# A change to a kernel

A Trainium2 kernel in raw Bass. Each change is traced through the code before it is run; then its result is given, and at the end why.

## The inputs

From the reference program:

~~~python
D_MODEL = 1024
BATCH = 1
SEQ = 256
DEPTH = 2
DEC_BATCH = 8
DEC_SEQ = 8
PAST_LEN = 2048
PAGE_SIZE = 128
BRANCH_W = D_MODEL
N_BRANCH = 3
D_FF = ((8 * D_MODEL // 3 + 127) // 128) * 128
CHUNK = 128
EPS = 1e-6
RET_HEADS = 8
RET_DK = BRANCH_W // RET_HEADS
RET_DV = BRANCH_W // RET_HEADS
RET_GN_EPS = 1e-5
ROPE_BASE = 10000.0
SSM_HEADDIM = 64
SSM_HEADS = BRANCH_W // SSM_HEADDIM
SSM_GROUPS = 2
SSM_STATE = 128
CONV_W = 4
CONV_DIM = BRANCH_W + 2 * SSM_GROUPS * SSM_STATE
RWKV_HEADDIM = 64
RWKV_HEADS = BRANCH_W // RWKV_HEADDIM
LORA_W = 64
LORA_A = 64
LORA_G = 128
RWKV_PROJ = 3 * BRANCH_W + LORA_W + LORA_A + LORA_G
RWKV_GN_EPS = 64e-5
N_MEM = 256
X_HEADS = 4
X_HEAD_DIM = D_MODEL // X_HEADS
RET_PROJ = 4 * BRANCH_W
SSM_PROJ = BRANCH_W + CONV_DIM + SSM_HEADS
GATE_PROJ = N_BRANCH * D_MODEL
PROJ = RET_PROJ + SSM_PROJ + RWKV_PROJ + GATE_PROJ
PROJ_SPLITS = [RET_PROJ, RET_PROJ + SSM_PROJ, RET_PROJ + SSM_PROJ + RWKV_PROJ]
~~~

The reference program's inputs, by name, type and shape:

~~~text
x_prompt: float32 [1, 256, 1024]
x_sample: float32 [8, 8, 1024]
mem_prompt: float32 [1, 256, 1024]
state_ret: float32 [2, 8, 8, 128, 128]
state_ssm: float32 [2, 8, 16, 64, 128]
state_conv: float32 [2, 8, 3, 1536]
state_rwkv: float32 [2, 8, 16, 64, 64]
state_shift: float32 [2, 8, 1, 3328]
cache_mem_k: float32 [2, 8, 256, 4, 256]
cache_mem_v: float32 [2, 8, 256, 4, 256]
ffa_norm: float32 [2, 1024]
ffa_w1: float32 [2, 1024, 2816]
ffa_w3: float32 [2, 1024, 2816]
ffa_w2: float32 [2, 2816, 1024]
mix_norm: float32 [2, 1024]
w_in: float32 [2, 1024, 13072]
ssm_conv_w: float32 [2, 4, 1536]
ssm_conv_b: float32 [2, 1536]
ssm_dt_bias: float32 [2, 16]
ssm_a_log: float32 [2, 16]
ssm_d: float32 [2, 16]
ssm_norm: float32 [2, 1024]
rwkv_mu: float32 [2, 3328]
rwkv_w0: float32 [2, 1024]
rwkv_w_w2: float32 [2, 64, 1024]
rwkv_a0: float32 [2, 1024]
rwkv_w_a2: float32 [2, 64, 1024]
rwkv_w_g2: float32 [2, 128, 1024]
rwkv_k_k: float32 [2, 1024]
rwkv_k_a: float32 [2, 1024]
rwkv_r_k: float32 [2, 16, 64]
rwkv_lnx_g: float32 [2, 1024]
rwkv_lnx_b: float32 [2, 1024]
w_branch: float32 [2, 3, 1024, 1024]
w_out: float32 [2, 1024, 1024]
xattn_norm: float32 [2, 1024]
mem_norm: float32 [2, 1024]
xattn_wq: float32 [2, 1024, 1024]
xattn_wk: float32 [2, 1024, 1024]
xattn_wv: float32 [2, 1024, 1024]
xattn_wo: float32 [2, 1024, 1024]
ffb_norm: float32 [2, 1024]
ffb_w1: float32 [2, 1024, 2816]
ffb_w3: float32 [2, 1024, 2816]
ffb_w2: float32 [2, 2816, 1024]
final_norm: float32 [1024]
~~~

## The kernel

This version passes the check below. Parts that the changes do not touch are left out, as marked.

~~~python
from contextlib import ExitStack, nullcontext
import math
import numpy as np
import concourse.bass as bass
from concourse import mybir
from concourse.alu_op_type import AluOpType as ALU
F32, F32R = mybir.dt.float32, mybir.dt.float32r
ACT = mybir.ActivationFunctionType
AX_X = mybir.AxisListType.X
P = 128
D = 1024
KT = D // P
L = 2
# ... lines 14 to 18 left out
EPS, RET_EPS, RWKV_EPS = 1e-6, 1e-5, 64e-5
# ... lines 20 to 29 left out
RING = 4
CW = 3 + TP + NS * (3 + SL)
_at = 0
PF = {}
# ... lines 34 to 44 left out
BASE = {}
_n = 0
for _s, _c in SEGS:
    BASE[_s] = _n
    _n += _c
CHUNKS = _n
RAW = ("pad", "pad2", "pad3")
AHEAD = 2
SPLIT = []
# ... lines 54 to 57 left out
FILLS = {"fill_rwkv": 0, "fill_ssd": 20}
FILLED = 40
STAGES = 2
RANK = {_p: _i for _i, _p in enumerate(SPLIT)}
AW = 34952
# ... lines 63 to 65 left out
XSCALE = float(D // NX) ** -0.5
gate_base = {"ffa13": 0, "ffa2": 0, "ffb13": FT, "ffb2": FT}
# ... lines 68 to 83 stand in the diff
    first = -two((s // 2 == t // 2) & (s % 2 == 0) & (t % 2 == 1))
    for pre, own in (("", s >= 0), ("s_", same)):
# ... lines 86 to 123 left out
CONST = {}
_n = 0
_tables = constants()
for _k, _v in _tables.items():
# ... lines 128 to 139 stand in the diff
        return self.hits
class Engine:
    def __init__(self, eng, own):
        self.eng, self.own, self.n = eng, own, 0
    def __call__(self, ins):
        self.n += 1
        ins.then_inc(self.own, 1)
        self.eng.wait_ge(self.own, self.n)
    def mark(self, ins, marks, name):
        value = marks.hit(name)
        ins.then_inc(marks.sem, 1)
        self.eng.wait_ge(marks.sem, value)
    def wait(self, marks, name):
        self.eng.wait_ge(marks.sem, marks.value[name])
    def restart(self):
        self.eng.sem_clear(self.own)
        self.n = 0
NORMS = ["ffa", "mix", "mem", "xattn", "ffb"]
# ... lines 158 to 160 left out
PARTS = range(4)
# ... lines 162 to 266 left out
def build(nc, ins, outs):
    with ExitStack() as ctx:
        def sem(name):
            return ctx.enter_context(nc.semaphore(name))
        ring = ctx.enter_context(nc.sbuf_tensor("ring", [P, RING, D], F32))
        w_high = ctx.enter_context(nc.sbuf_tensor("w_high", [P, AHEAD, D], F32R))
# ... lines 273 to 277 left out
        const = ctx.enter_context(nc.sbuf_tensor("const", [P, NCONST], F32))
# ... lines 279 to 285 left out
        gp = ctx.enter_context(nc.psum_tensor("gemm_banks", [P, RING, 512], F32))
# ... lines 287 to 294 left out
        class Region:
            def __init__(self, at=0, end=AW):
                self.at, self.end = at, end
# ... lines 298 to 311 left out
        def PR(name, i=0, parts=P):
            a, _ = PF[name]
            if isinstance(i, int):
                return par[0:parts, a + i:a + i + 1]
            return par[0:parts, bass.ds(i + a, 1)]
# ... lines 317 to 332 left out
        nroot, ninv = R(T), R(T)
# ... lines 334 to 361 left out
        S = split(flat(mixed)[:, 24 * T:24 * T + KT * C64], KT, C64)
# ... lines 363 to 408 left out
        seg, sco = R(2, 4, P), R(2, 4, P)
# ... lines 410 to 434 left out
        qm23 = R(2, 8, C64)
        otk = R(2, 2 * P)
# ... lines 437 to 451 stand in the diff
                ("shift_stored", 1), ("x_stored", 1), ("x_back", 1), ("ssd_stored", 1), ("ssd_back", 1), ("z_back", 1), ("vg_back", 1), ("gates_back", 2), ("stored", SAVES)]}
        def arrived(eng, layer, name, count=None):
# ... lines 454 to 466 stand in the diff
        n_add = marks("squares_added", ["mix", "mem", "xattn", "ffb", "next"])
        n_root = marks("norm_roots", NORMS)
        n_full = marks("normed", [(t, part) for t in NORMS for part in PARTS])
        high_here = marks("high_parts", [(t, part) for t in PAIRS for part in PARTS])
        low_here = marks("low_parts", [(t, part) for t in PAIRS for part in PARTS])
# ... lines 472 to 475 left out
        rw = {e: marks(f"rwkv_{n}", rwkv_steps(e)) for e, n in (("P", "products"), ("V", "vector"), ("A", "copies"))}
# ... lines 477 to 482 left out
        cv_a = marks("conv_silu", list(range(CB)))
        ss = {e: marks(f"ssd_{n}", ssd_steps(e)) for e, n in (("P", "products"), ("V", "vector"), ("A", "scalar"))}
# ... lines 485 to 492 stand in the diff
                for d in range(step):
                    if d == at_:
                        work(i, c)
                    if whole or start + c + AHEAD + d in RANK:
                        split_chunk(i, unit, start + c + AHEAD + d)
# ... lines 498 to 502 left out
            for c in range(max(n, 0) * unit, count, step):
                turn(0, c, False)
        def gate_bank(c):
            return gp[:, 1 + c % 3, 0:T]
        def fill_bank(seg, c):
# ... lines 508 to 523 stand in the diff
                n = src.shape[-1]
                sp.dma_start(ring[:, slot, 0:n], src[layer, at]).then_inc(w_here[slot], 16)
# ... lines 526 to 532 stand in the diff
                    src, at0 = (ins["w2"], at2) if name in ("ffa2", "ffb2") else (ins["w"], at8)
                    b = BASE[name]
                    if name in RAW:
                        for c in range(b, b + count):
                            sp.wait_ge(chunk_done, c - RING + 1)
                            sp.sem_inc(w_here[c % RING], 16)
                        continue
# ... lines 540 to 547 stand in the diff
                        load(layer, (b + done) % RING, src, at0 + done, b + done - RING + 1)
                        if filled[0][1] == b + done - RING:
                            store(*filled.pop(0))
# ... lines 551 to 557 left out
                    if src is ins["w2"]:
                        at2 += count
                    else:
# ... lines 561 to 575 stand in the diff
                pool.dma_start(dst, src).then_inc(dma["stored"][0], 16)
                return 1
# ... lines 578 to 584 stand in the diff
                for c in range(AHEAD):
                    weights(0, RING, BASE[seg] + c)
# ... lines 587 to 593 stand in the diff
                pool.wait_ge(psum_free, evacuated["ffa2"])
                first_weights("rwkv")
                pool.memset(bd, 0.0).then_inc(blocks_zeroed, 1)
                pool.wait_ge(n_full.sem, n_full.value[("mix", PARTS[-1])])
                pool.dma_start(lora_w, ins["lora"][l]).then_inc(dma["lora_here"][0], 16)
                pool.dma_start(outs["x"], x).then_inc(dma["x_stored"][0], 16)
                fill("rwkv", AHEAD, RT // 2)
                arrived(pool, l, "x_stored")
                pool.dma_start(conv_s, ins["conv"][l]).then_inc(dma["conv_here"][0], 16)
                fill("rwkv", RT // 2, RT)
                fill("fill_rwkv", 0, AHEAD + 2)
                pool.wait_ge(pre_v.sem, pre_v.value["mixed"])
                pool.dma_start(outs["shift"][l], sh_out).then_inc(dma["shift_stored"][0], 16)
                fill("fill_rwkv", AHEAD + 2, PREP_FILLS + AHEAD)
                for c in range(NCH):
                    for g in GROUPS:
                        pool.wait_ge(rw["V"].sem, rw["V"].value[(c, "done", g)])
                    for b in (2 * c, 2 * c + 1):
                        pool.dma_start(sample_state(b), ins["rwkv"][l, b]).then_inc(dma["rwkv_states_here"][0], 16)
                pool.wait_ge(rw["A"].sem, rw["A"].value[(NCH - 1, "scaled", GROUPS[-1])])
                n += save(outs["p_rwkv"][l], S)
                fill("fill_rwkv", PREP_FILLS + AHEAD, 19)
                pool.wait_ge(rw["V"].sem, rw["V"].value[("updated", KT - 1)])
# ... lines 617 to 621 left out
                pool.sem_inc(rw_saved, 1)
                fill("ssm", AHEAD, 1 + CB)
                fill("fill_ssd", 0, AHEAD)
                for s in range(STAGES):
                    pool.wait_ge(fill_stored[s], 16 * (KT // STAGES))
                pool.wait_ge(hn_v.sem, hn_v.value[("rw", "done")])
                pool.dma_start(z, outs["fill"][:, 0:KT]).then_inc(dma["z_back"][0], 16)
                for b in SAMPLES:
                    pool.dma_start(ssS[:, b], ins["ssm"][l, b]).then_inc(dma["ssd_states_here"][0], 16)
                pool.wait_ge(cv_first.sem, cv_first.value[CB - 1])
# ... lines 632 to 636 left out
                pool.wait_ge(ss["V"].sem, ss["V"].value[(1, "state")])
# ... lines 638 to 651 left out
                pool.wait_ge(rt["V"].sem, rt["V"].value[(1, 1, "out")])
                n += save(outs["p_ret"][l], Sp)
                for j in range(4):
                    if j == 1:
                        for s in range(STAGES):
                            pool.wait_ge(fill_stored[s], 16 * (FILLED // STAGES))
                        pool.wait_ge(hn_v.sem, hn_v.value[("ret", "done")])
                        pool.dma_start(gates[2], outs["fill"][:, 4 * KT:5 * KT]).then_inc(dma["gates_back"][0], 16)
                        arrived(pool, l, "ssd_stored")
                        arrived(pool, l, "x_stored")
                        pool.dma_start(rb_back, outs["ssd"]).then_inc(dma["ssd_back"][0], 16)
                    pool.wait_ge(rt["V"].sem, rt["V"].value[("update", j)])
                    for b in (j, j + 4):
                        n += save(outs["s_ret"][l, b], Sr[:, b])
                pool.dma_start(gates[1], outs["fill"][:, 3 * KT:4 * KT]).then_inc(dma["gates_back"][0], 16)
                arrived(pool, l, "stored", n)
                pool.dma_start(x, outs["x"]).then_inc(dma["x_back"][0], 16)
                pool.dma_start(mem, ins["mem"]).then_inc(dma["mem_here"][0], 16)
                def load_k(b):
                    pool.dma_start(kc[b], ins["kc"][l, b]).then_inc(dma[f"k_here{b}"][0], 16)
                def load_v(b):
                    pool.dma_start(vc[b], ins["vc"][l, b]).then_inc(dma[f"v_here{b}"][0], 16)
                pool.wait_ge(psum_free, evacuated["rwkv_out"])
# ... lines 675 to 678 left out
                pool.wait_ge(psum_free, evacuated["memk"])
                n += save(outs["mk"][l], kT)
                pool.wait_ge(psum_free, evacuated["memv"])
                n += save(outs["mv"][l], vf)
                pool.wait_ge(low_here.sem, low_here.value[("xattn", PARTS[-1])])
# ... lines 684 to 686 left out
                pool.wait_ge(at["P"].sem, at["P"].value[("v", 1)])
                load_k(3)
                load_v(3)
                pool.wait_ge(psum_free, evacuated["xq"])
                load_k(4)
                load_v(4)
                for b in (6, 7):
                    pool.wait_ge(at["P"].sem, at["P"].value[("s", 2 * NX + b - 6)])
                    load_k(b)
                for b in (5, 6, 7):
                    pool.wait_ge(at["P"].sem, at["P"].value[("o", 2 * NX + b - 5)])
# ... lines 698 to 707 stand in the diff
            def projection(seg, n=T, tag=None):
                b, count = BASE[seg], dict(SEGS)[seg]
                def chunk(s, c, first):
                    pe.wait_ge(weights_high, c + (RANK[b] + 1))
                    pe.wait_ge(psum_free, c + (b + 1))
                    slot, dst = (RANK[b] + s) % AHEAD, gp[:, s, 0:n]
                    w = lambda k: slice(k * P, (k + 1) * P)
                    if first is True and tag:
                        for k in range(KT):
                            if k % 2 == 0:
                                need(high_here, (tag, k // 2))
                            mm(dst, w_high[:, slot, w(k)], in_high[:, k, 0:n], start=(k == 0), stop=False)
                        pe.wait_ge(weights_split, c + (RANK[b] + 1))
# ... lines 721 to 726 left out
                        ins_.then_inc(high_used, 1)
                        ins_ = mm(dst, w_low[:, slot, w(KT - 1)], in_high[:, KT - 1, 0:n], start=False, stop=True)
                    else:
# ... lines 730 to 732 left out
                        pe.wait_ge(weights_split, c + (RANK[b] + 1))
                        for k in range(KT):
                            ins_ = mm(dst, w_low[:, slot, w(k)], in_high[:, k, 0:n], start=False, stop=(k == KT - 1))
                            if k == 0:
                                ins_.then_inc(high_used, 1)
                    ins_.then_inc(chunk_done, 3 if seg == "rwkv" and first == "last" else 1)
# ... lines 739 to 751 left out
            def square_sums(seg, sq):
                need(n_add, ADDED[seg])
                mm(mp[:, 0, 0:T], K("ones"), sq[:, 0], start=True, stop=False)
                pe.wait_ge(squared, SQUARED[seg] + KT)
                ins_ = mm(mp[:, 0, 0:T], K("ones"), sq[:, KT - 1], start=False, stop=True)
                if seg == "ffb2":
# ... lines 758 to 764 stand in the diff
                    pe.wait_ge(weights_high, RANK[pos] + 1)
                    if seg == "fill_ssd" or c >= PREP_FILLS:
                        pe.wait_ge(psum_free, RING + pos)
                    elif c < 2:
                        pe.wait_ge(psum_free, RING + BASE["rwkv"] + RT - 2)
                    else:
                        pe.wait_ge(psum_free, RING + pos - 1)
                    slot, dst = RANK[pos] % AHEAD, fill_bank(seg, c)
                    for k in range(KT):
                        w = slice(k * P, (k + 1) * P)
                        mm(dst, w_high[:, slot, w], in_high[:, k], start=(k == 0), stop=False)
                        mm(dst, w_high[:, slot, w], in_low[:, k], start=False, stop=False)
                    pe.wait_ge(weights_split, RANK[pos] + 1)
                    for k in range(KT):
                        w = slice(k * P, (k + 1) * P)
                        ins_ = mm(dst, w_low[:, slot, w], in_high[:, k], start=False, stop=(k == KT - 1))
                        if k == 0:
                            ins_.then_inc(high_used, 1)
                    ins_.then_inc(chunk_done, 1)
                filled[seg] += count
            def fill_evacuated(seg):
                pe.wait_ge(psum_free, RING + BASE[seg] + filled[seg])
            def second_ff(seg):
                b, g0 = BASE[seg], gate_base[seg]
                for c in range(FT):
                    pe.wait_ge(weights_high, RANK[b] + c + 1)
                    slot = (RANK[b] + c) % AHEAD
                    here = [(j, *divmod(c * KT + j, FT)) for j in range(KT)]
                    for j, i, k in here:
                        if i == 0:
                            pe.wait_ge(acts_low, g0 + k + 1)
                        if k == 0 and i >= RING:
                            pe.wait_ge(psum_free, RING + b + 2 * (i - RING + 1))
                        dst, w = gp[:, i % RING, 0:T], slice(j * P, (j + 1) * P)
                        mm(dst, w_high[:, slot, w], act_high[:, k], start=(k == 0), stop=False)
                        mm(dst, w_high[:, slot, w], act_low[:, k], start=False, stop=False)
                    pe.wait_ge(weights_split, RANK[b] + c + 1)
                    for j, i, k in here:
                        dst, w = gp[:, i % RING, 0:T], slice(j * P, (j + 1) * P)
                        ins_ = mm(dst, w_low[:, slot, w], act_high[:, k], start=False, stop=(k == FT - 1))
                        if j == 0:
                            ins_.then_inc(high_used, 1)
                    ins_.then_inc(chunk_done, 3 if c == FT - 1 and seg == "ffa2" else 1)
# ... lines 808 to 811 left out
            def need(m, name):
                pe.wait_ge(m.sem, m.value[name])
# ... lines 814 to 836 left out
            def gate_chunks(start, end):
                for c in range(start, end):
                    pos = BASE["gates"] + c
                    pe.wait_ge(weights_high, RANK[pos] + 1)
                    pe.wait_ge(psum_free, RING + (pos - 2 if c >= 3 else BASE["gates"]))
                    slot, dst = RANK[pos] % AHEAD, gate_bank(c)
                    for k in range(KT):
                        w = slice(k * P, (k + 1) * P)
                        mm(dst, w_high[:, slot, w], in_high[:, k], start=(k == 0), stop=False)
                        mm(dst, w_high[:, slot, w], in_low[:, k], start=False, stop=False)
                    pe.wait_ge(weights_split, RANK[pos] + 1)
                    for k in range(KT):
                        w = slice(k * P, (k + 1) * P)
                        ins_ = mm(dst, w_low[:, slot, w], in_high[:, k], start=False, stop=(k == KT - 1))
                        if k == 0:
                            ins_.then_inc(high_used, 1)
                    ins_.then_inc(chunk_done, 1)
# ... lines 854 to 1196 left out
            def attention():
# ... lines 1198 to 1253 left out
                                              tile_position=(0, 32 * hd_), skip_group_check=True)
                    hit(ins_, M, (name, u))
# ... lines 1256 to 1268 stand in the diff
                projection("ssm")
                pe.wait_ge(psum_free, evacuated["ssm"])
                pe.sem_inc(chunk_done, 3)
# ... lines 1272 to 1285 left out
                projection("xo", tag="xo")
                square_sums("xo", nsq)
# ... lines 1288 to 1297 stand in the diff
            def rsqrt(root, sums_, inv, m, name):
                A_(f(root, sums_, ACT.Ln, bias=K("eps")[:, 0:1], scale=1.0 / D))
                A_.mark(f(inv, root, ACT.Exp, scale=-0.5), m, name)
            def weights(i, unit, pos):
                s, slot = pos % RING, RANK[pos] % AHEAD
# ... lines 1303 to 1312 stand in the diff
                if tag != "ffa":
                    act_.wait_ge(chunk_done, BASE[PAIRS[tag]])
                for part in PARTS:
                    if full is not None:
                        need(full, (tag, part))
# ... lines 1318 to 1324 stand in the diff
                    need(n_sum, tag)
                rsqrt(nroot, mp[:, 0, 0:T], ninv, n_root, tag)
            def square(seg, sq, i, evacuations):
                act_.wait_ge(psum_free, RING + BASE[seg] + evacuations)
                f(sq[:, i], x[:, i], ACT.Square).then_inc(squared, 1)
# ... lines 1330 to 1333 left out
            def silus(seg):
                b, g0 = BASE[seg], gate_base[seg]
                def silu(i, c):
                    act_.wait_ge(chunk_done, i * RING + (b + c + 1))
                    f(sil[:, c // 2 % 2, :], gp[:, c % RING, 0:T], ACT.Silu).then_inc(gated, 1)
                    weights(i, RING, b + c + AHEAD)
                    weights(i, RING, b + c + AHEAD + 1)
                    act_.wait_ge(psum_free, i * RING + (RING + b + c + 2))
                    f(act_high[:, i * 2 + c // 2, :], act[:, i * 2 + c // 2, :], ACT.Copy).then_inc(acts_high, 1)
                n = 2 * FT // RING - 1
                with act_.Fori(0, n) as i:
                    for c in range(0, RING, 2):
                        silu(i, c)
                for c in range(n * RING, 2 * FT, 2):
# ... lines 1348 to 1353 stand in the diff
                    for i in range(KT):
# ... lines 1355 to 1362 stand in the diff
                    act_.wait_ge(chunk_done, pos + 1)
                    if i >= STAGES:
                        act_.wait_ge(fill_stored[i % STAGES], 16 * (i // STAGES))
                    f(stage[:, i % STAGES], fill_bank(seg, c), ACT.Copy).then_inc(psum_free, 1)
                    weights(0, RING, pos + AHEAD)
                filled[seg] += count
            def rwkv_columns():
# ... lines 1370 to 1377 left out
                def keys(i):
                    act_.wait_ge(psum_free, RING + b + 3 + i)
# ... lines 1380 to 1382 left out
                for c in range(RT):
                    if c == 2:
                        act_.wait_ge(psum_free, RING + b + 2)
# ... lines 1386 to 1561 left out
            def retention():
                V, A, M = rt["V"], rt["A"], rt["P"]
                arrived(act_, layer, "vg_back")
                act_.wait_ge(psum_free, evacuated["ret"])
# ... lines 1566 to 1579 left out
            def attention():
                V, A, M = at["V"], at["A"], at["P"]
                for name, u in att_steps("A"):
# ... lines 1583 to 1592 left out
                    if name == "t":
                        need(M, ("t", u))
                        if u >= 2:
# ... lines 1596 to 1610 stand in the diff
                rwkv()
                ssm_columns()
# ... lines 1613 to 1632 left out
                act_.wait_ge(psum_free, evacuated["rwkv_out"])
# ... lines 1634 to 1647 left out
                arrived(act_, layer, "stored", SAVES)
                squares("xo", nsq)
# ... lines 1650 to 1665 stand in the diff
                dve.wait_ge(m.sem, m.value[name])
            def scale_all(dst, src, gain, inv, marked=None, m=None):
                for k in range(KT):
                    ins_ = stt(dst[:, k, :], src[:, k, :], PR(gain, k), inv, ALU.mult, ALU.mult)
                    if m is not None and k == KT - 1:
                        V_.mark(ins_, m, marked)
                    elif m is not None:
                        V_(ins_)
                return ins_
# ... lines 1675 to 1681 stand in the diff
                    weights(0, RING, BASE[seg] + c)
            def low_parts(tag, src):
                for part in PARTS:
                    g = slice(2 * part, 2 * part + 2)
# ... lines 1686 to 1694 left out
            def evacuate(seg, body, step=1, count=None, start=0, split_chunk=weights):
# ... lines 1696 to 1698 left out
                def work(i, c):
                    dve.wait_ge(chunk_done, i * RING + (b + c + step))
# ... lines 1701 to 1710 left out
            def gated_product(seg):
                b, g0 = BASE[seg], gate_base[seg]
                def product(i, c):
                    j = c // 2 % 2
                    weights(i, RING, b + c + AHEAD)
                    dve.wait_ge(chunk_done, i * RING + (b + c + 2))
                    dve.wait_ge(gated, i * 2 + (g0 + c // 2 + 1))
                    a = act[:, i * 2 + c // 2, :]
                    tt(a, sil[:, j], gp[:, (c + 1) % RING, 0:T], ALU.mult).then_inc(psum_free, 2)
                    weights(i, RING, b + c + AHEAD + 1)
                    dve.wait_ge(acts_high, i * 2 + (g0 + c // 2 + 1))
                    tt(act_low[:, i * 2 + c // 2, :], a, act_high[:, i * 2 + c // 2, :].bitcast(F32), ALU.subtract).then_inc(acts_low, 1)
# ... lines 1723 to 2179 left out
            def attention():
                V, A, M = at["V"], at["A"], at["P"]
                for name, u in att_steps("V"):
# ... lines 2183 to 2200 left out
                    if name == "o" and kind == "s":
                        need(M, ("turn", u))
                        t0_ = TP + 32 * (a // 4)
                        for d in range(2):
# ... lines 2205 to 2217 stand in the diff
                weights(0, RING, BASE["ffa13"])
                low_parts("ffa", h)
                weights(0, RING, BASE["ffa13"] + 1)
# ... lines 2221 to 2226 stand in the diff
                arrived(dve, layer, "shift_here")
                V_(tt(sh_in, sh_in, each(par[:, PF["mu"][0]:PF["mu"][0] + RT], NS), ALU.mult))
# ... lines 2229 to 2231 left out
                dve.wait_ge(psum_free, evacuated["ssm"])
                dve.sem_inc(psum_free, 3)
                ssd()
                dve.wait_ge(weights_split, RANK[BASE["ret"]] + AHEAD)
# ... lines 2236 to 2259 left out
                evacuate_squared("xo", nsq)
                normed("ffb", x, h, ninv)
# ... lines 2262 to 2271 stand in the diff
def _untile(a):
    *lead, p, k, n = a.shape
# ... lines 2274 to 2277 left out
def kernel(**inputs):
# ... lines 2279 to 2299 left out
        src = {"final_norm": lambda: np.tile(g["final_norm"][None], (L, 1)),
               "ssm_d": lambda: np.repeat(g["ssm_d"], 64, axis=1),
               "conv_w": lambda: g["ssm_conv_w"].reshape(L, -1), "conv_b": lambda: g["ssm_conv_b"]}
# ... lines 2303 to 2330 left out
    ins = {k[3:]: nc.dram_tensor(k, v.shape, F32, kind="ExternalInput").ap() for k, v in arrays.items()}
    outs = {k: nc.dram_tensor("out_" + k, v, F32, kind="ExternalOutput").ap() for k, v in shapes.items()}
# ... lines 2333 to 2347 left out
    return tuple(np.ascontiguousarray(r) for r in res)
~~~

## The check

Each version is built for the chip and then run in the instruction-level simulator with its race detector on. The run must end, and the outputs must be finite and agree with the reference within bounds. A version can fail by a data race, a semaphore race, a deadlock, NaN or inf, wrong values, a read of memory that it has not written, or a refusal by the build. The simulator fills memory that was never written with NaN and refuses most reads of bytes that still belong to an earlier tile. The race detector takes semaphore waits and drains, with what follows from them, as order. Queue order serves between TensorE's matmuls and transposes, except in the row-tile case below; on another engine it does not order a compute instruction's write after an earlier compute instruction's read, whatever the distance. It also counts as data races, when nothing orders them, two engines on one PSUM bank and 32-partition quadrant, reads included; two matmuls from different row tiles of one tiling mode into one bank and quadrant; and two Pool instructions in which different Q7 cores both read or both write the same 16 partitions, the cores being counted from each operand's start partition. A wait on an engine's compute instruction covers its earlier compute instructions. Most reads of SBUF or PSUM bytes last written under another tensor's name are refused, padding included.

## Change 1, to the kernel above

~~~diff
--- before.py
+++ after.py
@@ -68,16 +68,16 @@
 def constants():
     c = {}
     i = np.arange(P)
+    c["ones"] = np.ones((P, P))
+    c["eps"] = np.tile([[EPS, RET_EPS, RWKV_EPS, 10 * np.log(2)]], (P, 1))
     c["ident"] = np.eye(P)
     c["ident2"] = np.concatenate([np.eye(64), np.eye(64)])
-    c["ones"] = np.ones((P, P))
     c["bones"] = np.kron(np.eye(2), np.ones((64, 64)))
     pos = np.concatenate([np.arange(TP), np.tile(PAST + np.arange(SL), NS)]).astype(np.float32)
     fr = np.float32(10000.0) ** (-np.arange(64, dtype=np.float32) / np.float32(64))
     ang = (pos[None, :] * fr[:, None].astype(np.float32)).astype(np.float32)
     c["cos"] = np.tile(np.cos(ang), (2, 1))
     c["sin"] = np.concatenate([np.sin(ang), -np.sin(ang)])
-    c["eps"] = np.tile([[EPS, RET_EPS, RWKV_EPS, 10 * np.log(2)]], (P, 1))
     s, t = np.arange(64)[:, None], np.arange(64)[None, :]
     two = lambda m: np.concatenate([m, m]).astype(np.float64)
     same = s // SL == t // SL
@@ -128,12 +128,17 @@
     CONST[_k] = (_n, _v.shape[1])
     _n += _v.shape[1]
 NCONST = _n
+EARLY = CONST["ones"][1] + CONST["eps"][1]
+COUNTS = ["chunk_done", "psum_free", "weights_high", "weights_split", "high_used", "gated", "own_act", "own_dve", "acts_high",
+          "acts_low", "squared", "blocks_zeroed", "rw_saved"]
 class Marks:
-    def __init__(self, sem, names):
-        self.sem = sem
+    def __init__(self, sems, names):
+        self.sems, self.sem = sems, None
         self.value = {n: i + 1 for i, n in enumerate(names)}
         self.hits = 0
         assert len(self.value) == len(names)
+    def begin(self, layer):
+        self.sem, self.hits = self.sems[layer], 0
     def hit(self, name):
         self.hits += 1
         assert self.value[name] == self.hits, (name, self.value[name], self.hits)
@@ -437,15 +442,21 @@
         hsrc["ret"] = ra
         hsq = split(flat(qkvg)[:, 0:KT * T], KT, T)
         hroot = split(flat(qkvg)[:, KT * T:2 * KT * T], KT, T)
-        chunk_done, psum_free = sem("chunk_done"), sem("psum_free")
-        w_here = [sem(f"weights_here{s}") for s in range(RING)]
-        weights_high, weights_split, high_used = sem("weights_high"), sem("weights_split"), sem("high_used")
-        gated, own_act, own_dve = sem("gated"), sem("own_act"), sem("own_dve")
-        acts_high, acts_low = sem("acts_high"), sem("acts_low")
-        x_here = sem("x_here")
-        waits_taken, blocks_zeroed = sem("waits_taken"), sem("blocks_zeroed")
-        rw_saved = sem("rw_saved")
-        fill_stored = [sem(f"fill_stored{s}") for s in range(STAGES)]
+        counts = [{n: sem(f"{n}{l}") for n in COUNTS} for l in range(L)]
+        weights_here = [[sem(f"weights_here{l}_{s}") for s in range(RING)] for l in range(L)]
+        stores_done = [[sem(f"fill_stored{l}_{s}") for s in range(STAGES)] for l in range(L)]
+        chunk_done = psum_free = weights_high = weights_split = high_used = gated = own_act = own_dve = None
+        acts_high = acts_low = squared = blocks_zeroed = rw_saved = w_here = fill_stored = None
+        x_here, early_here, const_here = [sem(f"x_here{part}") for part in PARTS], sem("early_here"), sem("const_here")
+        waits_taken = sem("waits_taken")
+        def begin(l):
+            nonlocal chunk_done, psum_free, weights_high, weights_split, high_used, gated, own_act, own_dve
+            nonlocal acts_high, acts_low, squared, blocks_zeroed, rw_saved, w_here, fill_stored
+            (chunk_done, psum_free, weights_high, weights_split, high_used, gated, own_act, own_dve,
+             acts_high, acts_low, squared, blocks_zeroed, rw_saved) = [counts[l][n] for n in COUNTS]
+            w_here, fill_stored = weights_here[l], stores_done[l]
+            for m in all_marks:
+                m.begin(l)
         dma = {n: (sem(n), 16 * c) for n, c in
                [("par_here", 1), ("shift_here", 1), ("conv_here", 1), ("lora_here", 1), ("rwkv_states_here", NS), ("ssd_states_here", NS),
                 ("ret_states_here", NS), ("rettab_here", 1), ("mem_here", 1), *((f"{kv}_here{b}", 1) for kv in "kv" for b in range(NS)),
@@ -454,13 +465,12 @@
             s, whole = dma[name]
             eng.wait_ge(s, layer * whole + (whole if count is None else 16 * count))
             eng.sem_inc(waits_taken, 1)
-        squared, first_squares, first_added, layer_sums = sem("squared"), sem("first_squares"), sem("first_added"), sem("layer_sums")
+        first_squares, first_added, layer_sums = sem("first_squares"), sem("first_added"), sem("layer_sums")
         final_root, final_inv, final_done = (sem(f"final_{n}") for n in ("root", "inv", "done"))
-        layer_done, next_layer, sp_own, final_out = (sem("layer_done"), sem("next_layer"), sem("sp_own"),
-                                                     sem("final_out"))
+        final_out = sem("final_out")
         all_marks = []
         def marks(name, items):
-            m = Marks(sem(name), items)
+            m = Marks([sem(f"{name}{l}") for l in range(L)], items)
             all_marks.append(m)
             return m
         n_sq, n_sum = marks("norm_squares", ["mem"]), marks("norm_sums", SUMS)
@@ -485,8 +495,6 @@
         rt = {e: marks(f"ret_{n}", ret_steps(e)) for e, n in (("P", "products"), ("V", "vector"), ("A", "scalar"))}
         gate_open = marks("gate_sigmoids", [0, 1, 2])
         at = {e: marks(f"att_{n}", att_steps(e)) for e, n in (("P", "products"), ("V", "vector"), ("A", "scalar"))}
-        layer_sems = ([chunk_done, psum_free, weights_high, weights_split, high_used, gated, acts_high, acts_low, squared, own_act, own_dve] + w_here + [blocks_zeroed, rw_saved] + fill_stored
-                      + [m.sem for m in all_marks])
         evacuated = {s: RING + BASE[s] + c for s, c in SEGS}
         def splits(eng, split_chunk, start, count, work, unit=RING, step=1, at_=0):
             def turn(i, c, whole):
@@ -508,16 +516,21 @@
             if seg == "fill_ssd":
                 return gp[:, RING - 1, 0:T]
             return gp[:, RING - 2 + (c % 2 if c < PREP_FILLS else 0), 0:T]
-        def low_free(eng, i, unit, pos):
+        def low_free(eng, l, i, unit, pos):
             if not isinstance(i, int):
                 eng.wait_ge(chunk_done, i * unit + (pos - AHEAD + 1))
             elif RANK[pos] >= AHEAD:
                 eng.wait_ge(chunk_done, SPLIT[RANK[pos] - AHEAD] + 1)
+            elif l:
+                eng.wait_ge(counts[l - 1]["chunk_done"], SPLIT[RANK[pos] - AHEAD] + 1)
         block = ctx.enter_context(nc.Block())
         @block.sync
         def _(sp):
-            sp.dma_start(x, ins["x"]).then_inc(x_here, 16)
-            sp.dma_start(const[:], ins["const"]).then_inc(x_here, 16)
+            for part in PARTS:
+                g = slice(2 * part, 2 * part + 2)
+                sp.dma_start(x[:, g], ins["x"][:, g]).then_inc(x_here[part], 16)
+                if part == 0:
+                    sp.dma_start(const[:, 0:EARLY], ins["const"][:, 0:EARLY]).then_inc(early_here, 16)
             def load(layer, slot, src, at, wait):
                 if wait is not None:
                     sp.wait_ge(chunk_done, wait)
@@ -526,7 +539,8 @@
             def store(i, pos):
                 sp.wait_ge(psum_free, RING + pos + 1)
                 sp.dma_start(outs["fill"][:, i], stage[:, i % STAGES]).then_inc(fill_stored[i % STAGES], 16)
-            with sp.Fori(0, L) as layer:
+            for layer in range(L):
+                begin(layer)
                 at8 = at2 = 0
                 filled = []
                 for name, count in SEGS:
@@ -540,8 +554,12 @@
                     done = 0
                     if b == 0:
                         for c in range(RING):
+                            if layer:
+                                sp.wait_ge(counts[layer - 1]["chunk_done"], CHUNKS - RING + c + 1)
                             load(layer, c, src, c, None)
                         done = RING
+                        if layer == 0:
+                            sp.dma_start(const[:, EARLY:], ins["const"][:, EARLY:]).then_inc(const_here, 16)
                     if name in FILLS:
                         filled = [(FILLS[name] + c, b + c) for c in range(count)]
                     while filled and done < count:
@@ -561,15 +579,11 @@
                         at8 += count
                 for s in range(STAGES):
                     sp.wait_ge(fill_stored[s], 16 * (FILLED // STAGES))
-                sp.wait_ge(layer_done, (layer + 1) * 4)
-                sp.sem_inc(sp_own, 1)
-                for s in layer_sems:
-                    sp.sem_clear(s)
-                sp.sem_inc(next_layer, 1)
-        def layer_end(eng, layer):
-            eng.sem_inc(layer_done, 1)
-            eng.wait_ge(next_layer, layer + 1)
-            eng.sem_inc(sp_own, 1)
+            for part in PARTS:
+                g = slice(2 * part, 2 * part + 2)
+                sp.wait_ge(final_done, part + 1)
+                sp.dma_start(outs["y"][:, g], h[:, g]).then_inc(final_out, 16)
+            sp.wait_ge(final_out, 16 * len(PARTS))
         @block.gpsimd
         def _(pool):
             def save(dst, src):
@@ -578,7 +592,7 @@
             def weights(i, unit, pos):
                 slot = RANK[pos] % AHEAD
                 pool.wait_ge(weights_high, i * unit + (RANK[pos] + 1))
-                low_free(pool, i, unit, pos)
+                low_free(pool, l, i, unit, pos)
                 nc.gpsimd.tensor_tensor(w_low[:, slot], ring[:, pos % RING, 0:D], w_high[:, slot].bitcast(F32),
                                         ALU.subtract).then_inc(weights_split, 1)
             def first_weights(seg):
@@ -587,7 +601,10 @@
             def fill(seg, start, end):
                 for c in range(start, end):
                     weights(0, RING, BASE[seg] + c)
-            with pool.Fori(0, L) as l:
+            for l in range(L):
+                if l:
+                    pool.wait_ge(n_full.sem, n_full.value[("ffb", PARTS[-1])])
+                begin(l)
                 n = 0
                 pool.dma_start(par[:], ins["par"][l]).then_inc(dma["par_here"][0], 16)
                 pool.dma_start(sh_in, ins["shift"][l]).then_inc(dma["shift_here"][0], 16)
@@ -698,10 +715,6 @@
                     load_v(b)
                 arrived(pool, l, "stored", n)
                 arrived(pool, l, "shift_stored")
-                layer_end(pool, l)
-            pool.wait_ge(final_done, 1)
-            pool.dma_start(outs["y"], h).then_inc(final_out, 16)
-            pool.wait_ge(final_out, 16)
         @block.tensor
         def _(pe):
             mm, tr = nc.tensor.matmul, nc.tensor.transpose
@@ -758,7 +771,6 @@
                     ins_.then_inc(layer_sums, 1)
                 else:
                     hit(ins_, n_sum, ADDED[seg])
-            filled = dict.fromkeys(FILLS, 0)
             def fill(seg, count):
                 for c in range(filled[seg], filled[seg] + count):
                     pos = BASE[seg] + c
@@ -1256,13 +1268,17 @@
                 for name, u in att_steps("P"):
                     run(name, u)
                 need(V, ("o", len(UNITS) - 1))
-            pe.wait_ge(x_here, 32)
+            pe.wait_ge(early_here, 16)
             pe.wait_ge(first_added, 3)
             mm(mp[:, 0, 0:T], K("ones"), nsq[:, 0], start=True, stop=False)
             mm(mp[:, 0, 0:T], K("ones"), nsq[:, 1], start=False, stop=True).then_inc(layer_sums, 1)
-            with pe.Fori(0, L) as layer:
+            for layer in range(L):
+                begin(layer)
+                filled = dict.fromkeys(FILLS, 0)
                 projection("ffa13", tag="ffa")
                 pe.wait_ge(psum_free, evacuated["ffa13"])
+                if layer == 0:
+                    pe.wait_ge(const_here, 16)
                 second_ff("ffa2")
                 projection("rwkv", tag="mix")
                 rwkv()
@@ -1288,10 +1304,8 @@
                 projection("ffb13", tag="ffb")
                 pe.wait_ge(psum_free, evacuated["ffb13"])
                 second_ff("ffb2")
-                layer_end(pe, layer)
         @block.scalar
         def _(act_):
-            A_ = Engine(act_, own_act)
             f = nc.scalar.activation
             def need(m, name):
                 act_.wait_ge(m.sem, m.value[name])
@@ -1303,10 +1317,16 @@
                 act_.wait_ge(w_here[s], i * (16 * unit // RING) + 16 * (pos // RING + 1))
                 if RANK[pos] >= AHEAD:
                     act_.wait_ge(high_used, i * unit + (RANK[pos] - AHEAD + 1))
+                elif layer:
+                    act_.wait_ge(counts[layer - 1]["high_used"], len(SPLIT) - AHEAD + RANK[pos] + 1)
                 f(w_high[:, slot], ring[:, s, 0:D], ACT.Copy).then_inc(weights_high, 1)
             def first_weights(seg):
                 for c in range(AHEAD):
                     weights(0, RING, BASE[seg] + c)
+            def next_weights():
+                act_.wait_ge(weights_here[layer + 1][0], 16)
+                act_.wait_ge(high_used, len(SPLIT) - AHEAD + 1)
+                f(w_high[:, 0], ring[:, 0, 0:D], ACT.Copy).then_inc(counts[layer + 1]["weights_high"], 1)
             def stream(seg, work=lambda i, c: None, step=1):
                 splits(act_, weights, BASE[seg], dict(SEGS)[seg], work, RING, step)
             def high_parts(tag, src, full=None):
@@ -1318,7 +1338,8 @@
                     g = slice(2 * part, 2 * part + 2)
                     A_.mark(f(in_high[:, g, 0:src.shape[-1]], src[:, g], ACT.Copy), high_here, (tag, part))
             def norm(tag):
-                nc.scalar.preload_act_table_set("natural_log_exp_and_others")
+                if tag != "ffa":
+                    nc.scalar.preload_act_table_set("natural_log_exp_and_others")
                 if tag == "ffa":
                     act_.wait_ge(layer_sums, layer + 1)
                 else:
@@ -1348,6 +1369,8 @@
                     silu(0, c)
                 act_.wait_ge(gated, g0 + FT)
                 second = {"ffa13": "ffa2", "ffb13": "ffb2"}[seg]
+                if seg == "ffb13":
+                    nc.scalar.preload_act_table_set("natural_log_exp_and_others")
                 for c in range(FT):
                     if c + AHEAD < FT:
                         weights(0, RING, BASE[second] + c + AHEAD)
@@ -1355,8 +1378,9 @@
                         if (FT * i + FT - 1) // KT == c:
                             if i == KT - 1 and seg == "ffa13":
                                 first_weights("rwkv")
+                            if i == KT - 1 and seg == "ffb13" and layer + 1 < L:
+                                next_weights()
                             square(second, nsq, i, 2 * (i + 1) if i < KT - 1 else FT + (2 if seg == "ffa13" else 0))
-            filled = dict.fromkeys(FILLS, 0)
             def fill(seg, count):
                 for c in range(filled[seg], filled[seg] + count):
                     i, pos = FILLS[seg] + c, BASE[seg] + c
@@ -1596,15 +1620,22 @@
                             need(M, ("o", u - 2))
                         A_.mark(f(probT[:, u % 2], bank(2 + u % 2)[:, 0:2 * P].rearrange("p (a b) -> p a b", b=P), ACT.Copy),
                                 A, ("t", u))
-            act_.wait_ge(x_here, 32)
+            nc.scalar.preload_act_table_set("natural_log_exp_and_others")
             for part in PARTS:
+                act_.wait_ge(x_here[part], 16)
                 f(nsq[:, 2 * part:2 * part + 2], x[:, 2 * part:2 * part + 2], ACT.Square).then_inc(first_squares, 1)
-            with act_.Fori(0, L) as layer:
+            act_.wait_ge(early_here, 16)
+            for layer in range(L):
+                begin(layer)
+                A_, filled = Engine(act_, own_act), dict.fromkeys(FILLS, 0)
                 norm("ffa")
-                weights(0, RING, BASE["ffa13"])
+                if layer == 0:
+                    weights(0, RING, BASE["ffa13"])
                 high_parts("ffa", h, n_full)
                 weights(0, RING, BASE["ffa13"] + 1)
                 silus("ffa13")
+                if layer == 0:
+                    act_.wait_ge(const_here, 16)
                 norm("mix")
                 high_parts("mix", h, n_full)
                 rwkv_columns()
@@ -1650,16 +1681,12 @@
                 norm("ffb")
                 high_parts("ffb", h, n_full)
                 silus("ffb13")
-                act_.wait_ge(psum_free, evacuated["ffb2"])
-                layer_end(act_, layer)
-                A_.n = 0
             act_.wait_ge(layer_sums, L + 1)
             f(nroot, mp[:, 0, 0:T], ACT.Ln, bias=K("eps")[:, 0:1], scale=1.0 / D).then_inc(final_root, 1)
             act_.wait_ge(final_root, 1)
             f(ninv, nroot, ACT.Exp, scale=-0.5).then_inc(final_inv, 1)
         @block.vector
         def _(dve):
-            V_ = Engine(dve, own_dve)
             tt, ts, stt = nc.vector.tensor_tensor, nc.vector.tensor_scalar, nc.vector.scalar_tensor_tensor
             copy = nc.vector.tensor_copy
             def need(m, name):
@@ -1675,7 +1702,7 @@
             def weights(i, unit, pos):
                 slot = RANK[pos] % AHEAD
                 dve.wait_ge(weights_high, i * unit + (RANK[pos] + 1))
-                low_free(dve, i, unit, pos)
+                low_free(dve, layer, i, unit, pos)
                 tt(w_low[:, slot], ring[:, pos % RING, 0:D], w_high[:, slot].bitcast(F32), ALU.subtract).then_inc(weights_split, 1)
             def first_weights(seg):
                 for c in range(AHEAD):
@@ -2205,13 +2232,14 @@
                             ins_ = copy(ao[:, d:8:2, t0_:t0_ + 32],
                                         bank(4 + a // 4)[:, d * P:(d + 1) * P].rearrange("p (a b) -> p a b", b=32))
                             V_(ins_) if d == 0 else V_.mark(ins_, V, ("o", u))
-            dve.wait_ge(x_here, 32)
             for part in range(1, 4):
                 dve.wait_ge(first_squares, part + 1)
                 ins_ = tt(nsq[:, 0:2], nsq[:, 0:2], nsq[:, 2 * part:2 * part + 2], ALU.add)
                 ins_.then_inc(first_added, 1)
                 dve.wait_ge(first_added, part)
-            with dve.Fori(0, L) as layer:
+            for layer in range(L):
+                begin(layer)
+                V_ = Engine(dve, own_dve)
                 dve.sem_inc(psum_free, RING)
                 arrived(dve, layer, "par_here")
                 normed("ffa", x, h, ninv)
@@ -2221,6 +2249,8 @@
                 V_(ts(omu[:], par[:, PF["mu"][0]:PF["mu"][0] + RT], -1.0, 1.0, ALU.mult, ALU.add))
                 V_(ts(one_less[:], par[:, PF["k_a"][0]:PF["k_a"][0] + KT], -1.0, 1.0, ALU.mult, ALU.add))
                 gated_product("ffa13")
+                if layer == 0:
+                    dve.wait_ge(const_here, 16)
                 second_ff("ffa2")
                 normed("mix", x, h, ninv)
                 low_parts("mix", h)
@@ -2262,10 +2292,11 @@
                 low_parts("ffb", h)
                 gated_product("ffb13")
                 second_ff("ffb2")
-                layer_end(dve, layer)
-                V_.n = 0
             dve.wait_ge(final_inv, 1)
-            scale_all(h, x, "final_norm", ninv).then_inc(final_done, 1)
+            for k in range(KT):
+                ins_ = stt(h[:, k], x[:, k], PR("final_norm", k), ninv, ALU.mult, ALU.mult)
+                if k % 2:
+                    ins_.then_inc(final_done, 1)
 def _tiles(a):
     *lead, f, n = a.shape
     return np.ascontiguousarray(np.swapaxes(a.reshape(*lead, f // P, P, n), -3, -2))
~~~

### Trace

1. The hunks in order.
- `constants()`: moves "ones" and "eps" to columns 0..131.
- `EARLY` = 128 + 4 = 132. `Marks` gets one semaphore per layer, selected by `begin`.
- Semaphores: 13 counts, four `weights_here` and two `fill_stored` per layer; four `x_here`, `early_here`, `const_here`. The layer semaphores and `layer_sems` go.
- `low_free`: takes the layer and, for ranks below AHEAD in layer 1, waits on the previous layer's `chunk_done`.
- SP: split x and const loads, unrolled layers, new cross-layer waits before ring slots 0..3, y stored in four parts. `layer_end` and the clears go.
- Pool: waits for ("ffb", last part) before overwriting `par`.
- PE: `filled` per layer, early and late const waits.
- ACT: a cross-layer `high_used` wait, `next_weights`, moved table preloads, split x waits.
- DVE: new `low_free` argument, `const_here` wait, final norm in eight steps with `final_done` on odd k.

2. Does the semaphore number fit the 256 on the core that the Trainium skill gives, of which some are reserved? Counts 26, ring 8, stores 4, x and const 6, `waits_taken` 1. The visible DMA table has 9 + 16 + 9 = 34, and six or so single ones follow. Marks number about thirty, doubled to about sixty. That is roughly 145. Some declarations are left out, but the number likely fits.

3. Are const columns read before they land? The first PE matmul reads `K("ones")`, 128 columns, after `pe.wait_ge(early_here, 16)`. ACT reads `K("eps")` after its own `early_here` wait. Columns from 132 up are loaded on `const_here`, awaited by PE before `second_ff("ffa2")`, by ACT before `norm("mix")` and by DVE before `second_ff("ffa2")`. The printed ffa13 paths use none of the later tables.

4. Are the first squares ordered? ACT waits for `x_here[part]` at 16 before each Square. DVE reads nsq only after `first_squares`, whose value 2 comes after parts 0 and 1. DVE touches x first in `normed`, behind `n_root`, which follows `layer_sums` and so all four squares. Those waits cover the x loads.

5. Does `par` get overwritten too early? Pool, at l = 1, waits on layer 0's `n_full` for ("ffb", 3) because `begin(1)` comes after that wait. The printed gate and second feed-forward code names no `PR`. The last printed reader is the ffb norm, so this closes. `final_norm` is tiled over both layers, so layer 1's copy serves the end.

6. Build-time state. `begin` resets `hits` for every Marks at each engine's layer start, so `hit` asserts values from 1 again. `A_`, `V_` and `filled` are closure names bound before use. Integer layers suit `arrived`: layer 1 waits for `1*whole + whole`, on semaphores never cleared.

7. Now the cross-layer ring load. SP for layer 1 does `sp.wait_ge(counts[layer - 1]["chunk_done"], CHUNKS - RING + c + 1)` and then `load(layer, c, src, c, None)` into ring slot c. Which chunk last used slot c in layer 0? Weights sit at `ring[:, pos % RING]`, so the wait fits only if CHUNKS is a multiple of 4.

8. CHUNKS modulo 4. D_FF = ((2730 + 127)//128)*128 = 2816, so FT = 22. ffa13 has 2*FT = 44 chunks and ffa2 has 22, in sum 66. The final ffa2 chunk increments `chunk_done` by 3, that is, itself and two of a pad: 68. rwkv has 3328/128 = 26 and also ends with 3: 28. ssm has 1 + CB = 13 and gets `sem_inc(chunk_done, 3)`: 16. These are the three names in RAW. Their use is to keep bases aligned: `projection` writes bank s = c % 4 after `psum_free >= c + b + 1`, which means chunk pos - 4 was evacuated, so b must be a multiple of 4. ffb13 follows that rule too, since it is a `projection`. From there 44 + 22 = 66 chunks follow, and ffb2's last chunk increments by 1 only, with no fourth pad. SEGS itself is left out, but these printed increments and waits give CHUNKS = 4m + 66, so CHUNKS mod 4 = 2.

9. Slots at the end of layer 0. Let N = CHUNKS. Position N-4 is in slot 2, N-3 in slot 3, N-2 in slot 0, N-1 in slot 1. The load for c = 0 waits for `chunk_done >= N - 3`: positions up to N-4 are done. Slot 0 still carries chunk N-2. For c = 1 the wait is N-2, and slot 1 still carries N-1. For c = 2 and 3 the last users N-4 and N-3 are done at N-1 and N, so those two are ordered.

10. Could chunk N-2 nevertheless have been read out of the ring by then? Its low split is `ring[:, pos % RING, 0:D]` minus w_high on DVE, after `low_free`. With RANK past AHEAD, `low_free` waits for `chunk_done >= SPLIT[RANK - 2] + 1` = N-4+1 = N-3. That is the same value that releases SP. So the DVE read of slot 0 and the DMA write of slot 0 both start from the same increment, with nothing between them. SP waits on no `weights_split` or `weights_high`, and the `fill_stored` waits concern stores done long before. The same pair repeats for slot 1 at N-2 with the split of N-1. This is an unordered read and write on every schedule.

11. The w_high side. `next_weights` writes `w_high[:, 0]` after `high_used >= len(SPLIT) - 1`. Pads are 2 + 2 + 3 = 7 chunks. If SPLIT holds the rest (its construction is left out), its length is even minus 7, which is odd. The last rank, len-1, is then even and sits in slot 0, while the wait covers only rank len-2 in slot 1. PE can still be reading slot 0 for the last ffb2 chunk. The `low_free` wait for layer 1 has the same parity: rank 0 waits for `SPLIT[-2]`, though `SPLIT[-1]` used its slot. DVE reaches that only after the norm, so the low side is ordered by `layer_sums`. The high side is a second race.

12. Deadlock? `next_weights` sits at c = 21, after all ffb2 weights were issued by c + AHEAD < FT. PE can finish up to N without ACT's last square, and SP's wait at N-3 is met. No cycle appears there.

13. Layer start of `psum_free`. DVE does `sem_inc(psum_free, RING)` on layer 1's semaphore after layer 0's evacuations were issued. PE's first ffa13 matmul needs ("ffa", 0) of `high_here`, which stands behind `n_full`, `n_root`, `layer_sums` and all eight squares after their evacuations. Banks are ordered.

14. Final stores. `final_done` comes at k = 1, 3, 5, 7, and SP waits for part + 1 before storing h parts 2*part and 2*part + 1. A wait on one DVE instruction covers the earlier ones, so this is in order.

15. Weighing. The ring prefetch across the layer boundary takes slot c to be last used by CHUNKS - 4 + c, while the chunk count is 2 modulo 4. The DMA into ring slots 0 and 1 is unordered against the splits of the last two ffb2 chunks. The w_high prefetch in step 11 is a likely second race, and wrong values could follow from either. The race detector should meet a data race first. What remains uncertain is the unseen SEGS list.

Verdict before the run: it fails with a data race (chance of passing: 10 in 100).

### Result

The version failed with a data race.

~~~text
RaceCondition: Single-core race (core 0)
WRITE(ring) without proper synchronization with prior op READ(ring) which is Activation instruction #816, but this WRITE is only synchronized with Activation instructions through #813. The current op is SDMA packets on HWDGE queue of SP (qSPDynamicHW) engines 0,1,2,3,4,5,6,7,8,9,10,11,12,13,14,15 (#345 on engine 0).
Prior Instruction I-21364 : ACT Activation wait:S[high_used0]>=296 out=[dt.float32r@w_high_set+1024:[[2048, 128], [1, 1024]]] in=[dt.float32@ring_set:[[4096, 128], [1, 1024]], 0, 1, 0] func=ActivationFunctionType.Copy  update:S[weights_high0]++1
Current Instruction I-1052 :  SP DMACopy wait:S[chunk_done0]>=303 out=[dt.float32@ring_set:[[4096, 128], [1, 1024]]] in=[dt.float32@in_w_set+33423360:[[1024, 128], [1, 1024]]] queue=qSPDynamicHW mode=Copy oob_is_err=True cce_op=AluOpType.bypass single_packet=False ant_dge_precooked=True  update:S[weights_here1_0]+=16
~~~

## Trying a fix

Steps 8 to 10 found this fault. SP's wait for `chunk_done0` at 303 makes `CHUNKS` 306; slot 0 last held chunk 304, rank 297, whose Activation copy waits for `high_used0` at 296. Slots need 305, 306, 303 and 304. Step 11's parity slip needs mending too.

~~~diff
--- before.py
+++ after.py
@@ -523,5 +523,5 @@
                 eng.wait_ge(chunk_done, SPLIT[RANK[pos] - AHEAD] + 1)
             elif l:
-                eng.wait_ge(counts[l - 1]["chunk_done"], SPLIT[RANK[pos] - AHEAD] + 1)
+                eng.wait_ge(counts[l - 1]["chunk_done"], SPLIT[-1] + 1)
         block = ctx.enter_context(nc.Block())
         @block.sync
@@ -556,5 +556,5 @@
                         for c in range(RING):
                             if layer:
-                                sp.wait_ge(counts[layer - 1]["chunk_done"], CHUNKS - RING + c + 1)
+                                sp.wait_ge(counts[layer - 1]["chunk_done"], CHUNKS - (CHUNKS - 1 - c) % RING)
                             load(layer, c, src, c, None)
                         done = RING
@@ -1319,5 +1319,5 @@
                     act_.wait_ge(high_used, i * unit + (RANK[pos] - AHEAD + 1))
                 elif layer:
-                    act_.wait_ge(counts[layer - 1]["high_used"], len(SPLIT) - AHEAD + RANK[pos] + 1)
+                    act_.wait_ge(counts[layer - 1]["high_used"], len(SPLIT))
                 f(w_high[:, slot], ring[:, s, 0:D], ACT.Copy).then_inc(weights_high, 1)
             def first_weights(seg):
@@ -1326,5 +1326,5 @@
             def next_weights():
                 act_.wait_ge(weights_here[layer + 1][0], 16)
-                act_.wait_ge(high_used, len(SPLIT) - AHEAD + 1)
+                act_.wait_ge(high_used, len(SPLIT))
                 f(w_high[:, 0], ring[:, 0, 0:D], ACT.Copy).then_inc(counts[layer + 1]["weights_high"], 1)
             def stream(seg, work=lambda i, c: None, step=1):
~~~

Each ring slot now waits for its own last chunk, whose matmuls follow both the copy and the split. `w_high` and `w_low` wait for the last rank. The new risk is a deadlock in `next_weights`, but PE's last chunk needs only weights that ACT issued before it and the split on DVE, so no cycle shows. Other cross-layer reuse in left-out lines could still hold a hidden race; passing is the likelier outcome. Chance of passing: 77 in 100.

The patched version passed the check.

The run confirms that the four patched waits together give a passing version; it was not run on a chip. The patch cures the ring fault. No run tested the `w_high` and `w_low` waits alone. By the code the wait in `next_weights` is needed. The `w_low` wait mends no race, since `layer_sums` already orders that side, as step 11 says; the try was wrong to count it as needed. The wait in `weights` keeps its value of 299, because in layer 1 only rank 1 reaches it. The waits for slots 0 and 1 come two chunks later, and `next_weights` waits for one more rank. A wait of SP on `weights_split` for those slots would likely serve too.

## Why change 1 failed

The rule is in the code: a ring slot may be reloaded only after its last user is done. Before the change the layer end protected the reload, since SP waited on `layer_done` from the engines.

A chip could be harmed: the DMA can replace weights that ACT, or the low split, still reads.

The trace in hindsight. Steps 8 to 10 decided it: the remainder of 2, and slots 0 and 1 released two chunks early. The message names ACT's high copy, while step 10 follows the low split; both read position 304 under the same missing order.

Step 11 rested on the unseen SPLIT. The message supports it: 306 less 7 pads is 299, and position 304 has rank 297. Its w_high race was real in the code, though not run to a report: `high_used` at 298 covers rank 297, while rank 298 used slot 0. The patched version waits for `len(SPLIT)` there, so it lacks that fault.

To carry over. When a drained loop boundary becomes a prefetch across iterations, take the number of uses of each ring (chunks for `ring`, ranks for `w_high`) modulo its depth, find the last user of each slot, and check that the new wait covers that user's last access.
